# Hybrid attention and expert-mixture layers, then windowed attention and convolutional feed-forward

A Trainium2 kernel in raw Bass, and a series of changes to it. Each change is traced through the code, then its result is given.

The sync engine streams weight chunks through a six-slot `ring`; each DMA into a slot raises that slot's `full` semaphore by 16, and each chunk consumed by the tensor engine raises `multiplied` by one. After 48 modulation chunks, two layers run gated linear attention, latent attention and a 16-expert mixture, followed by windowed attention, two feed-forward blocks and a gated short convolution. The tensor engine accumulates into four two-bank PSUM pairs, `PA` to `PD`, and the scalar and vector engines exchange intermediates through blocks of `AR` and `XH`. In the expert loop the scalar engine writes `Silu` of the gate into one of two `SG` buffers, the vector engine multiplies it by the up result in `PB`, and the tensor engine applies the down weights. Every hand-over between engines is a counted semaphore wait, with loop-scaled counts inside each `Fori`.

## The inputs

The reference program's inputs, by name, type and shape:

~~~text
x: float32 [1, 256, 1024]
c: float32 [1, 1024]
positions: int32 [1, 256]
ada_w: float32 [2, 1024, 6144]
ada_b: float32 [2, 6144]
norm1_g: float32 [2, 1024]
w_in: float32 [2, 1024, 4768]
hg_lb_logits: float32 [2, 512]
hg_norm_g: float32 [2, 512]
q_norm_g: float32 [2, 384]
w_q_up: float32 [2, 384, 768]
kv_norm_g: float32 [2, 256]
w_kv_up: float32 [2, 256, 1024]
w_br_a: float32 [2, 512, 1024]
w_br_b: float32 [2, 512, 1024]
w_out: float32 [2, 1024, 1024]
norm2_g: float32 [2, 1024]
w_router: float32 [1024, 16]
router_bias: float32 [16]
w_gate: float32 [2, 16, 1024, 512]
w_up: float32 [2, 16, 1024, 512]
w_down: float32 [2, 16, 512, 1024]
final_g: float32 [1024]
c_2: float32 [1, 1024]
ctx_2: float32 [1, 256, 1024]
c_ctx_2: float32 [1024]
ada_w_2: float32 [2, 1024, 6144]
ada_b_2: float32 [2, 6144]
norm_mix_2: float32 [2, 1024]
norm_ffn_2: float32 [2, 1024]
ffn_w_up_2: float32 [2, 1024, 5632]
ffn_conv_2: float32 [2, 3, 5632]
ffn_w_down_2: float32 [2, 2816, 1024]
win_w_qkv_2: float32 [1, 1024, 1536]
win_q_norm_2: float32 [1, 64]
win_k_norm_2: float32 [1, 64]
win_sink_2: float32 [1, 16]
win_w_o_2: float32 [1, 1024, 1024]
sc_w_in_2: float32 [1, 1024, 3072]
sc_conv_2: float32 [1, 3, 1024]
sc_w_out_2: float32 [1, 1024, 1024]
ax_w_qkv_2: float32 [0, 1024, 1536]
ax_q_norm_2: float32 [0, 128]
ax_k_norm_2: float32 [0, 128]
ax_w_o_2: float32 [0, 1024, 1024]
ml_w_in_2: float32 [0, 1024, 3088]
ml_b_gate_2: float32 [0, 16]
ml_h_norm_2: float32 [0, 256]
ml_w_out_2: float32 [0, 1024, 1024]
~~~

## The kernel

This version passes the check below. Parts that the changes do not touch are left out, as marked.

~~~python
import concourse.bass as bass
from concourse import mybir
from contextlib import ExitStack
import numpy as np
F32 = mybir.dt.float32
I32 = mybir.dt.int32
ALU = mybir.AluOpType
ACT = mybir.ActivationFunctionType
AXX = mybir.AxisListType.X
P = 128
D = 1024
KT = D // P
S = 256
DEPTH = 2
EPS = 1e-6
RING, CHUNK = 6, 4096
HG_HEADS, HG_D, CH = 4, 128, 64
MLA_HEADS, NOPE, ROPE, MLA_V = 8, 64, 32, 64
DQK = NOPE + ROPE
QL, KVL = 384, 256
NE, NG, EG, DE = 16, 4, 4, 512
WH, WKV, WHD = 16, 4, 64
FF = 2816
FT = FF // P
LEVELS = (32, 16, 8, 4, 2, 1, 0)
C_ID, C_ONE, C_INV, C_PR, C_MM, N_C1 = np.cumsum([0, 128, 128, 1, 32, 384]).tolist()
C_LV = N_C1
C_RT = C_LV + 64 * len(LEVELS)
C1_OVER = C_PR
D_B64, D_P64, D_SEL, D_COS, D_SIN, D_WM, N_C2 = np.cumsum([0, 128, 128, 256, 256, 256, 512]).tolist()
V_NG = 0
V_FIN = V_NG + 64
V_HG = V_FIN + 8
V_CL = V_HG + 8
V_LB = V_CL + 10
V_RB = V_LB + 8
V_C = V_RB + 16
V_ADAB = V_C + 32
V_WQ = V_ADAB + 192
V_WK = V_WQ + 1
V_SINK = V_WK + 1
V_FC = V_SINK + 16
V_SC = V_FC + 264
N_V = V_SC + 24
LAYER1 = 64
ADA = 48
def stack_program(nc, T, out):
    ctx = ExitStack()
    with ctx:
        def sb(name, shape, dt=F32):
            return ctx.enter_context(nc.sbuf_tensor(name, shape, dt))
        def sem(name):
            return ctx.enter_context(nc.semaphore(name))
        ring = [sb(f"ring{i}", [P, CHUNK]) for i in range(RING)]
        XH = sb("XH", [P, 8192])
        AR = sb("AR", [P, 16 * 1024])
        CS = sb("CS", [P, C1_OVER + N_C2])
        VEC = sb("VEC", [P, N_V])
        WR = sb("WR", [P, KT, NE])
        CACT = sb("CACT", [P, 2, KT, 2])
        MOD = sb("MOD", [P, 2, DEPTH, 48, 2])
        COEF = sb("COEF", [P, 2, DEPTH, 2, KT, 2])
        RST = sb("RST", [P, 512])
        LB = sb("LB", [P, 2, 2, 4])
        SM = sb("SM", [P, 208])
        EPSC = sb("EPSC", [P, 1])
        pair = [ctx.enter_context(nc.psum_tensor(f"pair{i}", [P, 1024], F32)) for i in range(4)]
        PA, PB, PC, PD = [q[:, :] for q in pair]
        def blk(i, n=1024):
            return AR[:, i * 1024:i * 1024 + n]
# ... lines 71 to 73 left out
        F = [XH[:, 4096 + 1024 * i:5120 + 1024 * i] for i in range(4)]
        X2 = XH[:, 4096:8192].rearrange("p (t n) -> p t n", t=KT)
        H2 = XH[:, 0:4096].rearrange("p (t n) -> p t n", t=KT)
        SCO_, R_BI, R_RK, R_GE = [SM[:, 32 * i:32 * i + 32] for i in range(4)]
        R_GS, R_GR, R_GG = [SM[:, 128 + 8 * i:136 + 8 * i] for i in range(3)]
        R_DN = SM[:, 152:154]
        DEC, BLAST = SM[:, 156:172], SM[:, 172:188]
        NM, RSUM = SM[:, 188:196], SM[:, 196:204]
        WNM, WRS, WES = [SM[:, 8 * i:8 * i + 8].rearrange("p (a n) -> p a n", a=2) for i in range(3)]
        LVM = CS[:, C_LV:C_RT].bitcast(mybir.dt.bfloat16)
        RT = CS[:, C_RT:C_RT + 2 * S]
        KR = XH[64:96, 4096 + 1536:4096 + 1536 + S]
        LRS = F[3][:, 0:512].rearrange("p (a n) -> p a n", a=2)
        CVT = [AR[:, (12 + j) * 1024:(13 + j) * 1024].rearrange("p (h n) -> p h n", h=2) for j in range(2)]
        GU = [blk(12), blk(13)]
        POS, ANG, KK = [AR[0:DQK, 1024 * i:1024 * i + S] for i in range(3)]
        def h_count(n):
            return n + 1 if n < 4 else n
# ... lines 92 to 101 left out
        bra_mul brb_mul merged_ready
        rt_ready rt_sig comb_ready diag_ready cbc_ready cbc_copied sg_ready gu_ready he_ready acc_zero
        wq_copied wsum_ready wstd_ready wn_ready wrot_ready wroped k_dup kdup_copied wv_copied
        wsq_ready ot_ready ot_copied
        cv_mid cv_conv cv_silu ff_act gc_copied scv_ready sc_mid scz_ready""".split()
        s = {n: sem(n) for n in names}
        full = [sem(f"slot{i}_full") for i in range(RING)]
        block = ctx.enter_context(nc.Block())
        def first(l):
            return ADA + l * LAYER1
        HFc, HQc, HIc, HGc, L1c, L2c, GTc, QUc, KVc, BAc, BBc, WOc, MOEc = 0, 1, 2, 3, 4, 5, 6, 10, 11, 12, 13, 14, 16
        B2 = ADA + DEPTH * LAYER1
        WQKV, WWO, FF0 = B2, B2 + 3, B2 + 5
        FFC = 11 + 6
        SCI, SCO, FF1 = FF0 + FFC, FF0 + FFC + 6, FF0 + FFC + 8
        @block.sync
        def _(sp):
            def put(c, src, shape, i=0):
                if not isinstance(c, int) or c >= RING:
                    sp.wait_ge(s["multiplied"], i + (c - RING + 1))
                dst = ring[c % RING][:, 0:shape[0] * shape[1]].rearrange("p (t n) -> p t n", t=shape[0])
                sp.dma_start(dst, src).then_inc(full[c % RING], 16)
            def cols(w, a, n):
                return w[:, a:a + n].rearrange("(t p) n -> p t n", p=P)
            sp.dma_start(VEC[:, :], T["vec"]).then_inc(s["vec_in"], 16)
            sp.dma_start(CS[:, 0:N_C1], T["const1"]).then_inc(s["const1_in"], 16)
            sp.dma_start(LVM, T["levels"]).then_inc(s["levels_in"], 16)
            sp.dma_start(POS.bitcast(I32), T["pos"]).then_inc(s["pos_in"], 16)
            sp.dma_start(X1, T["x"].rearrange("(t p) n -> p t n", p=P)).then_inc(s["x_in"], 16)
            sp.dma_start(WR[:, :, :], T["w_router"].rearrange("(t p) n -> p t n", p=P)).then_inc(s["router_in"], 16)
            for a, w in enumerate((T["ada_w"], T["ada_w_2"])):
                for l in range(DEPTH):
                    for k in range(12):
                        put(24 * a + 12 * l + k, cols(w[l, :, :], 512 * k, 512), (8, 512))
            for l in range(DEPTH):
                c0, w_in = first(l), T["w_in"][l, :, :]
                put(c0 + HFc, cols(w_in, 512, 512), (8, 512))
                put(c0 + HQc, cols(w_in, 0, 512), (8, 512))
                put(c0 + HIc, cols(w_in, 1024, 512), (8, 512))
                put(c0 + HGc, cols(w_in, 1536, 512), (8, 512))
                put(c0 + L1c, cols(w_in, 2048, 512), (8, 512))
                put(c0 + L2c, cols(w_in, 2560, 160), (8, 160))
                for k in range(4):
                    put(c0 + GTc + k, cols(w_in, 2720 + 512 * k, 512), (8, 512))
                put(c0 + QUc, cols(T["w_q_up"][l, :, :], 0, 768), (3, 768))
                put(c0 + KVc, cols(T["w_kv_up"][l, :, :], 0, 1024), (2, 1024))
                put(c0 + BAc, cols(T["w_br_a"][l, :, :], 0, 1024), (4, 1024))
                put(c0 + BBc, cols(T["w_br_b"][l, :, :], 0, 1024), (4, 1024))
                for k in range(2):
                    put(c0 + WOc + k, cols(T["w_out"][l, :, :], 512 * k, 512), (8, 512))
                m0 = c0 + MOEc
                def expert(w, e, t):
                    return w[l, bass.ds(e, 1), :, :].rearrange("a (t p) n -> p (a t) n", p=P)
                put(m0, expert(T["w_gate"], 0, 8), (8, 512))
                put(m0 + 1, expert(T["w_up"], 0, 8), (8, 512))
                with sp.Fori(0, 7) as i:
                    for j in range(2):
                        c = m0 + 2 + 3 * j
                        put(c, expert(T["w_gate"], i * 2 + (1 + j), 8), (8, 512), i * 6)
                        put(c + 1, expert(T["w_up"], i * 2 + (1 + j), 8), (8, 512), i * 6)
                        put(c + 2, expert(T["w_down"], i * 2 + j, 4), (4, 1024), i * 6)
                put(m0 + 44, expert(T["w_gate"], 15, 8), (8, 512))
                put(m0 + 45, expert(T["w_up"], 15, 8), (8, 512))
                put(m0 + 46, expert(T["w_down"], 14, 4), (4, 1024))
                put(m0 + 47, expert(T["w_down"], 15, 4), (4, 1024))
                if l == DEPTH - 1:
                    sp.wait_ge(s["om_copied"], 3 * DEPTH)
                    sp.wait_ge(s["bra_mul"], 2 * DEPTH)
                    sp.dma_start(CS[:, C1_OVER:C1_OVER + N_C2], T["const2"]).then_inc(s["const2_in"], 16)
                    sp.dma_start(X2[:, :, S:2 * S], T["ctx"].rearrange("(t p) n -> p t n", p=P)).then_inc(s["ctx_in"], 16)
            for k in range(3):
                put(WQKV + k, cols(T["win_w_qkv"], 512 * k, 512), (8, 512))
            for k in range(2):
                put(WWO + k, cols(T["win_w_o"], 512 * k, 512), (8, 512))
            def ffn(c0, l):
                up = T["ffn_w_up"][l, :, :].rearrange("(t p) (h n) -> p t h n", p=P, h=2)
                for k in range(11):
                    c = c0 + k
                    sp.wait_ge(s["multiplied"], c - RING + 1)
                    dst = ring[c % RING][:, :].rearrange("p (t h n) -> p t h n", t=KT, h=2)
                    for h in range(2):
                        sp.dma_start(dst[:, :, h, :], up[:, :, h, 256 * k:256 * k + 256])\
                            .then_inc(full[c % RING], 8 * 2)
                dn = T["ffn_w_down"][l, :, :]
                for half in range(2):
                    for k, (a, n) in enumerate(((0, 8), (8, 8), (16, 6))):
                        put(c0 + 11 + 3 * half + k, cols(dn[a * P:(a + n) * P, :], 512 * half, 512), (n, 512))
            ffn(FF0, 0)
            for half in range(2):
                for k, part in enumerate((1, 2, 0)):
                    put(SCI + 3 * half + k, cols(T["sc_w_in"], 1024 * part + 512 * half, 512), (8, 512))
            for k in range(2):
                put(SCO + k, cols(T["sc_w_out"], 512 * k, 512), (8, 512))
            ffn(FF1, 1)
            sp.wait_ge(s["x_done"], 9)
            sp.dma_start(out.rearrange("(t p) n -> p t n", p=P), X2[:, :, 0:S]).then_inc(s["out_stored"], 16)
            sp.wait_ge(s["out_stored"], 16)
        def extra(c):
            n = 0
            for f in (FF0, FF1):
                n += sum(1 for k in range(f, f + 11) if k <= c and k % RING == c % RING)
            return n
        @block.tensor
        def _(pe):
            def arrived(c, i=0):
                pe.wait_ge(full[c % RING], i * 16 + 16 * (c // RING + 1 + extra(c)))
            def view(c, t, n):
                return ring[c % RING][:, 0:t * n].rearrange("p (t n) -> p t n", t=t)
            def mm(o, lhsT, rhs, start, stop, **kw):
                return pe.matmul(o, lhsT, rhs, start=start, stop=stop, **kw)
            def features(c, outs, rhs, n_k=KT, width=512, M=P, i=0):
                arrived(c, i)
                w = view(c, n_k, width)
                for m, o in enumerate(outs):
                    for t in range(n_k):
                        last = mm(o, w[:, t, m * M:m * M + M], rhs(t), t == 0, t == n_k - 1)
                return last
            def done(last):
                last.then_inc(s["multiplied"], 1)
            pe.wait_ge(s["const1_in"], 16)
            for a in range(2):
                if a == 0:
                    pe.wait_ge(s["cact_ready"], 1)
                with pe.Fori(0, 4) as i:
                    for k in range(RING):
                        pe.wait_ge(full[k], i * 16 + 16 * (4 * a + 1))
                        w = view(k, KT, 512)
                        for m in range(4):
                            col = (i + 4 * a) * 48 + (8 * k + 2 * m)
                            for t in range(KT):
                                last = mm(PA[:, bass.ds(col, 2)], w[:, t, m * P:m * P + P], CACT[:, a, t, :],
                                          t == 0, t == KT - 1)
                        done(last)
            def sums(n, H, N):
                pe.wait_ge(s["squares_ready"], n + 1)
                for t in range(KT):
                    last = mm(PD[:, 0:N], ones, H[:, t, :], t == 0, t == KT - 1)
                last.then_inc(s["sums_ready"], 1)
            def h_arrived(n):
                pe.wait_ge(s["h_act"], h_count(n))
                pe.wait_ge(s["h_dve"], h_count(n))
            def half(q, m, N=S):
                return q[:, m * N:m * N + N]
            for l in range(DEPTH):
                c0 = first(l)
                sums(2 * l, H1, S)
                h_arrived(2 * l)
                hk = lambda t: H1[:, t, :]
                done(features(c0 + HFc, [half(PA, m) for m in range(4)], hk))
                done(features(c0 + HQc, [half(PB, m) for m in range(4)], hk))
                arrived(c0 + HIc)
                w = view(c0 + HIc, KT, 512)
# ... lines 254 to 256 left out
                done(last)
                done(features(c0 + HGc, [half(PD, m) for m in range(4)], hk))
                pe.wait_ge(s["hf_sig"], l + 1)
                done(features(c0 + L1c, [half(PA, m) for m in range(4)], hk))
                pe.wait_ge(s["hq_silu"], l + 1)
                arrived(c0 + L2c)
                w = view(c0 + L2c, KT, 160)
                for t in range(KT):
                    mm(PB[:, 0:S], w[:, t, 0:P], hk(t), t == 0, t == KT - 1)
                for t in range(KT):
                    last = mm(PB[64:96, 512:512 + S], w[:, t, P:160], hk(t), t == 0, t == KT - 1)
                done(last)
                pe.wait_ge(s["v_copied"], l + 1)
                done(features(c0 + GTc, [half(PC, m) for m in range(4)], hk))
                pe.wait_ge(s["lat1_copied"], l + 1)
                pe.wait_ge(s["lat2_copied"], l + 1)
# ... lines 273 to 278 left out
                last.then_inc(s["lat_sums"], 1)
                done(features(c0 + GTc + 1, [half(PA, m) for m in range(4)], hk))
                done(features(c0 + GTc + 2, [half(PB, m) for m in range(4)], hk))
                pe.wait_ge(s["gates_act"], 4 * l + 1)
                done(features(c0 + GTc + 3, [half(PC, m) for m in range(4)], hk))
                KD, KDT = blk(7), F[2]
# ... lines 285 to 289 left out
                QE = [blk(5), blk(0)]
                KE = [blk(6), blk(1)]
# ... lines 292 to 306 left out
                VT = blk(9)
# ... lines 308 to 318 left out
                ST = XH[:, 2048:2048 + 1536]
# ... lines 320 to 322 left out
                ATT, QB = blk(10), blk(8)
# ... lines 324 to 331 left out
                CL = XH[:, 4096:4096 + 1280].rearrange("p (t n) -> p t n", t=5)
# ... lines 333 to 359 left out
                QH = AR[:, 4 * 1024:4 * 1024 + 9 * S]
# ... lines 361 to 367 left out
                KH = AR[:, 7 * 1024:9 * 1024].rearrange("p (h n) -> p h n", h=8)
# ... lines 369 to 371 left out
                def scores(u):
                    qb, h0, nh, nk = units[u]
                    o = PA if u % 2 == 0 else PC
                    for h in range(nh):
                        last = mm(o[:, h * nk:h * nk + nk], Q3[0:DQK, h0 + h, qb * P:qb * P + P],
                                  KH[0:DQK, h0 + h, 0:nk], True, True)
                    last.then_inc(s["sc_ready"], 1)
# ... lines 379 to 406 left out
                OA = F[3].rearrange("p (t n) -> p t n", t=4)
                OM = blk(2).rearrange("p (t n) -> p t n", t=4)
                pe.wait_ge(s["sm_max"], 3 * l + 3)
                done(features(c0 + BAc, [half(PA if m < 4 else PB, m % 4) for m in range(8)],
                              lambda t: OA[:, t, :], 4, 1024))
                pe.wait_ge(s["om_copied"], 3 * l + 3)
                done(features(c0 + BBc, [half(PC if m < 4 else PD, m % 4) for m in range(8)],
                              lambda t: OM[:, t, :], 4, 1024))
                MG = AR[:, 12 * 1024:14 * 1024].rearrange("p (t n) -> p t n", t=8)
                pe.wait_ge(s["merged_ready"], l + 1)
                done(features(c0 + WOc, [half(PA, m) for m in range(4)], lambda t: MG[:, t, :]))
                done(features(c0 + WOc + 1, [half(PB, m) for m in range(4)], lambda t: MG[:, t, :]))
                n = 2 * l + 1
                sums(n, H1, S)
                h_arrived(n)
                pe.wait_ge(s["router_in"], 16)
                for m in range(2):
                    for t in range(KT):
                        last = mm(PD[:, 512 + NE * m:512 + NE * m + NE], H1[:, t, m * P:m * P + P], WR[:, t, :],
                                  t == 0, t == KT - 1)
                last.then_inc(s["rt_ready"], 1)
                m0 = c0 + MOEc
                HE = [AR[:, (6 + j) * 1024:(7 + j) * 1024].rearrange("p (t n) -> p t n", t=4) for j in range(2)]
                def gate(c, e, i=0, wait=True):
                    if wait:
                        pe.wait_ge(s["sg_ready"], i * 2 + (16 * l + e))
                    done(features(c, [half(PA, m) for m in range(4)], hk, i=i))
                def up(c, e, i=0, wait=True):
                    if wait:
                        pe.wait_ge(s["gu_ready"], i * 2 + (16 * l + e))
                    done(features(c, [half(PB, m) for m in range(4)], hk, i=i))
                def down(c, e, i=0, parity=0):
                    arrived(c, i)
                    pe.wait_ge(s["he_ready"], i * 2 + (16 * l + e + 1))
                    w = view(c, 4, 1024)
                    for m in range(8):
                        for t in range(4):
                            last = mm(half(PC if m < 4 else PD, m % 4), w[:, t, m * P:m * P + P], HE[parity][:, t, :],
                                      False, False, skip_group_check=True)
                    done(last)
                gate(m0, 0, wait=False)
                up(m0 + 1, 0, wait=False)
                for g in range(4):
                    for m in range(2):
                        pe.wait_ge(s["diag_ready"], 8 * l + 2 * g + m + 1)
                        if g >= 1 and m == 0:
                            pe.wait_ge(s["cbc_copied"], 4 * l + g)
                        mm(PC[:, 512 * m:512 * m + 512], ones, blk(9 + m, 512), True, True).then_inc(s["cbc_ready"], 1)
# ... lines 455 to 457 left out
                for q in (PC, PD):
                    for m in range(2):
                        mm(q[:, 512 * m:512 * m + 512], blk(11, 128), XH[:, 2048:2560], True, False, skip_group_check=True)
                with pe.Fori(0, 7) as i:
                    for j in range(2):
                        c = m0 + 2 + 3 * j
# ... lines 464 to 475 left out
            def banks(n0):
                return [(PA, PB, PC, PD)[(n0 + k) // 2 % 4][:, ((n0 + k) % 2) * 512:((n0 + k) % 2) * 512 + 512]
                        for k in range(4)]
            h2k = lambda t: H2[:, t, :]
            done(features(WQKV, banks(0), h2k))
            done(features(WQKV + 1, banks(4), h2k))
            pe.wait_ge(s["wq_copied"], 2)
            arrived(WQKV + 2)
# ... lines 484 to 491 left out
            QT = [AR[:, k * 1024:k * 1024 + 1024] for k in range(5)]
# ... lines 493 to 512 left out
            KDUP = AR[:, 5 * 1024:7 * 1024].rearrange("p (g n) -> p g n", g=4)
            WV = blk(7).rearrange("p (t n) -> p t n", t=4)
            Q2 = AR[:, 0:4096].rearrange("p (t n) -> p t n", t=8)
            units = [(t, k) for t in range(8) for k in range(3)]
            def wscores(u):
# ... lines 518 to 520 left out
                if u >= 2:
                    pe.wait_ge(s["sm_max"], 3 * DEPTH + u - 1)
                if kind < 2:
                    lo = 64 * kind
# ... lines 525 to 534 left out
            def wweighted(u):
                t, kind = units[u]
                g = t // 2
                pe.wait_ge(s["p_ready"], 3 * DEPTH + u + 1)
                if u >= 1:
                    pe.wait_ge(s["pt_ready"], 3 * DEPTH + u)
                pr = blk(12 + u % 2)
                for m in range(8):
# ... lines 543 to 548 left out
                last.then_inc(s["p_turned"], 1)
                pe.wait_ge(s["pt_ready"], 3 * DEPTH + u + 1)
                pt = blk(14 + u % 2)
                o = PD[:, 512 * (t % 2):512 * (t % 2) + 512]
# ... lines 553 to 571 left out
            OT = AR[:, 8 * 1024:12 * 1024].rearrange("p (t n) -> p t n", t=8)
            pe.wait_ge(s["ot_copied"], 8)
            done(features(WWO, banks(0), lambda t: OT[:, t, :]))
            done(features(WWO + 1, banks(4), lambda t: OT[:, t, :]))
            def ffn(l, c0, n, H, N):
                sums(n, H, N)
# ... lines 578 to 592 left out
                A = AR[:, 0:22 * N].rearrange("p (t n) -> p t n", n=N)
# ... lines 594 to 607 left out
            HL = XH[:, 0:2048].rearrange("p (t n) -> p t n", t=8)
# ... lines 609 to 611 left out
            for hf in range(2):
                if hf:
                    pe.wait_ge(s["gc_copied"], 1)
                done(features(SCI + 3 * hf, [half(PA, m) for m in range(4)], hl))
                if hf:
                    pe.wait_ge(s["scv_ready"], 1)
                done(features(SCI + 3 * hf + 1, [half(PB, m) for m in range(4)], hl))
                done(features(SCI + 3 * hf + 2, [half((PC, PD)[hf], m) for m in range(4)], hl))
            Z = AR[:, 0:2048].rearrange("p (t n) -> p t n", t=8)
            pe.wait_ge(s["scz_ready"], 2)
            done(features(SCO, [half(PA, m) for m in range(4)], lambda t: Z[:, t, :]))
            done(features(SCO + 1, [half(PB, m) for m in range(4)], lambda t: Z[:, t, :]))
            ffn(1, FF1, 8, HL, S)
        @block.scalar
        def _(act):
            steps = [0]
            def step(ins):
                steps[0] += 1
                ins.then_inc(s["act_step"], 1)
            def settle():
                act.wait_ge(s["act_step"], steps[0])
            def multiplied(c):
                act.wait_ge(s["multiplied"], c + 1)
            A = act.activation
# ... lines 636 to 641 left out
            def squares(n, X, H):
                if n == 0:
                    act.wait_ge(s["x_in"], 16)
                else:
                    act.wait_ge(s["x_done"], n)
                if n == 5:
                    act.wait_ge(s["ctx_in"], 16)
                A(H, X, ACT.Square).then_inc(s["squares_ready"], 1)
# ... lines 650 to 663 left out
            EE = blk(4)
            for l in range(DEPTH):
# ... lines 666 to 676 left out
                SQ = AR[:, 4 * 1024:4 * 1024 + 1280]
# ... lines 678 to 712 left out
                QH = AR[:, 4 * 1024:4 * 1024 + 9 * S]
# ... lines 714 to 722 left out
                def soft(u, nh, nk):
                    act.wait_ge(s["sm_max"], 3 * l + u + 1)
                    pr = blk(10)
                    for h in range(nh):
                        ins = A(pr[:, h * nk:h * nk + nk], pr[:, h * nk:h * nk + nk], ACT.Exp,
                                bias=NM[:, h:h + 1], accum_out=RSUM[:, h:h + 1])
                    ins.then_inc(s["sm_exp"], 1)
                def turned(u):
                    act.wait_ge(s["p_turned"], 3 * l + u + 1)
                    A(blk(0), PB, ACT.Copy).then_inc(s["pt_ready"], 1)
# ... lines 733 to 738 left out
                        o_, i_ = OMf[:, :, 0:P], PD.rearrange("p (t n) -> p t n", t=4)[:, :, 0:P]
                    else:
                        o_ = OMf[:, 2 * u - 2:2 * u, P:2 * P]
                        i_ = PD.rearrange("p (t n) -> p t n", t=4)[:, 2 * u - 2:2 * u, P:2 * P]
                    A(o_, i_, ACT.Copy).then_inc(s["om_copied"], 1)
                norm(2 * l + 1, X1, H1, S, 0, l, 1, 1)
                act.wait_ge(s["rt_ready"], l + 1)
                A(SCO_, PD[:, 512:512 + 2 * NE], ACT.Sigmoid).then_inc(s["rt_sig"], 1)
                m0 = c0 + MOEc
                SG = [blk(4), blk(5)]
                multiplied(m0)
                A(SG[0], PA, ACT.Silu).then_inc(s["sg_ready"], 1)
                CB = AR[:, 0:4096].rearrange("p (e t) -> p e t", e=16)
                for g in range(4):
                    act.wait_ge(s["cbc_ready"], 8 * l + 2 * g + 2)
                    for m in range(2):
                        ins = A(CB[:, 4 * g:4 * g + 4, m * P:m * P + P],
                                PC[:, 512 * m:512 * m + 512].rearrange("p (e t) -> p e t", e=4), ACT.Copy)
                    ins.then_inc(s["cbc_copied"], 1)
                with act.Fori(0, 7) as i:
                    for j in range(2):
                        act.wait_ge(s["gu_ready"], i * 2 + (16 * l + 1 + j))
                        act.wait_ge(s["multiplied"], i * 6 + (m0 + 2 + 3 * j + 1))
                        A(SG[(1 + j) % 2], PA, ACT.Silu).then_inc(s["sg_ready"], 1)
                multiplied(m0 + 44)
                act.wait_ge(s["gu_ready"], 16 * l + 14)
                A(SG[1], PA, ACT.Silu).then_inc(s["sg_ready"], 1)
            squares(4, X1, H1)
            act.wait_ge(s["sums_ready"], 5)
            A(RST[:, 0:S], PD[:, 0:S], ACT.Sqrt, scale=1.0 / D, bias=EPSC[:, 0:1]).then_inc(s["std_ready"], 1)
            norm(5, X2, H2, 512, 1, 0, 0, 2)
            QT = [AR[:, k * 1024:k * 1024 + 1024] for k in range(5)]
            pairs = [(PA, WQKV), (PB, WQKV), (PC, WQKV + 1), (PD, WQKV + 1), (PA, WQKV + 2)]
            for u in range(4):
                multiplied(pairs[u][1])
                A(QT[u], pairs[u][0], ACT.Copy).then_inc(s["wq_copied"], 1)
            multiplied(WQKV + 2)
            A(blk(7), PB, ACT.Copy).then_inc(s["wv_copied"], 1)
            A(QT[4], PA, ACT.Copy).then_inc(s["wq_copied"], 1)
            del pairs
            def wsquare(u):
                act.wait_ge(s["wq_copied"], u + 1)
                if u >= 2:
                    act.wait_ge(s["wsum_ready"], u - 1)
                A(XH[:, 2048 * (u % 2):2048 * (u % 2) + 1024], QT[u], ACT.Square).then_inc(s["wsq_ready"], 1)
# ... lines 784 to 795 left out
            def wsoft(u):
                t, kind = u // 3, u % 3
                act.wait_ge(s["sm_max"], 3 * DEPTH + u + 1)
                pr = blk(12 + u % 2)
                if kind < 2:
# ... lines 801 to 814 left out
            OT = AR[:, 8 * 1024:12 * 1024].rearrange("p (t n) -> p t n", t=8)
            wsoft(0)
            for u in range(24):
                if u + 1 < 24:
                    wsoft(u + 1)
                act.wait_ge(s["p_turned"], 3 * DEPTH + u + 1)
                if u >= 2:
                    act.wait_ge(s["ot_ready"], u - 1)
# ... lines 823 to 829 left out
            def bank(k):
                return (PA, PB, PC, PD)[k // 2][:, (k % 2) * 512:(k % 2) * 512 + 512]
# ... lines 832 to 834 left out
                    b0 = (4 * ((j // 2) % 2) + 2 * (j % 2))
                    multiplied(c0 + j // 2)
                    tmp = CVT[j % 2]
                    if j >= 2:
                        act.wait_ge(s["ff_act"], 22 * l + j - 1)
                    for h in range(2):
                        w1 = VEC[:, V_FC + 132 * l + 44 + 22 * h + j:V_FC + 132 * l + 44 + 22 * h + j + 1]
                        A(tmp[:, h, 0:N], bank(b0 + h)[:, 0:N], ACT.Copy, scale=w1).then_inc(s["cv_mid"], 1)
                    act.wait_ge(s["cv_conv"], 2 * (22 * l + j) + 1)
                    A(tmp[:, 0, 0:N], tmp[:, 0, 0:N], ACT.Silu).then_inc(s["cv_silu"], 1)
            ffn(0, FF0, 6, X2, H2, 512)
            HL = XH[:, 0:2048].rearrange("p (t n) -> p t n", t=8)
            XL = X2[:, :, 0:S]
            norm(7, XL, HL, S, 1, 1, 0, 1)
            GC, CV = blk(2), blk(3)
            for hf in range(2):
                if hf:
                    act.wait_ge(s["scv_ready"], 1)
                multiplied(SCI + 3 * hf)
                A(GC, PA, ACT.Copy).then_inc(s["gc_copied"], 1)
                act.wait_ge(s["scv_ready"], hf + 1)
                if hf:
                    act.wait_ge(s["scz_ready"], 1)
                for m in range(4):
                    w1 = VEC[:, V_SC + 8 + 4 * hf + m:V_SC + 8 + 4 * hf + m + 1]
                    ins = A(blk(5)[:, m * S:m * S + S], CV[:, m * S:m * S + S], ACT.Copy, scale=w1)
                ins.then_inc(s["sc_mid"], 1)
            ffn(1, FF1, 8, XL, HL, S)
        @block.vector
        def _(dve):
            steps = [0]
            def step(ins):
                steps[0] += 1
                ins.then_inc(s["dve_step"], 1)
            def settle():
                dve.wait_ge(s["dve_step"], steps[0])
            def link(ins):
                step(ins)
                settle()
            def multiplied(c):
                dve.wait_ge(s["multiplied"], c + 1)
            V = dve
            V.memset(EPSC[:, :], EPS)
            V.wait_ge(s["vec_in"], 16)
# ... lines 879 to 917 left out
            COS, SIN = RT[64:96, 0:S], RT[64:96, S:2 * S]
# ... lines 919 to 922 left out
            for a in range(2):
                for l in range(DEPTH):
                    for k in range(2):
                        g0 = V_NG + ((a * 2 + l) * 2 + k) * 8
# ... lines 927 to 931 left out
            def norm(n, X, H, N, a, l, which, ws):
                V.wait_ge(s["std_ready"], n + 1)
                link(V.reciprocal(RST[:, 0:N], RST[:, 0:N]))
                r = RST[:, 0:N].rearrange("p (a n) -> p a n", a=1).to_broadcast([P, KT, N])
                V.tensor_tensor(H, X, r, ALU.mult).then_inc(s["scaled_ready"], 1)
                V.wait_ge(s["scaled_ready"], h_count(n))
                for t in range(4, 8):
                    for w in range(ws):
                        sl = H[:, t, w * S:w * S + S]
                        ins = V.tensor_scalar(sl, sl, COEF[:, a, l, which, t, w:w + 1],
                                              MOD[:, a, l, 24 * which + t, w:w + 1], ALU.mult, ALU.add)
                ins.then_inc(s["h_dve"], 1)
            def residual(X, ts, a, l, col, w=0):
                for n, (t, q) in enumerate(ts):
                    ins = V.scalar_tensor_tensor(X[:, t, :], q, MOD[:, a, l, col + t, w:w + 1], X[:, t, :], ALU.mult, ALU.add)
                return ins
            EE = blk(4)
            T = blk(11)
            MK = float(2.0 ** 64 - 2.0 ** 40)
            for l in range(DEPTH):
# ... lines 952 to 968 left out
                B = blk(2)
# ... lines 970 to 976 left out
                CL = XH[:, 4096:4096 + 1280].rearrange("p (t n) -> p t n", t=5)
# ... lines 978 to 983 left out
                def diff(n):
                    hs = LEVELS[n]
                    nb = 1024 // (2 * hs)
                    b3 = B.rearrange("p (c n) -> p c n", n=2 * hs)
                    e3 = EE.rearrange("p (c n) -> p c n", n=2 * hs)
                    ref = b3[:, :, hs - 1:hs].to_broadcast([P, nb, hs])
                    if n == 0:
                        V.wait_ge(s["lat_sums"], l + 1)
                    else:
                        V.wait_ge(s["lvl_qk"], 6 * l + n)
                    V.tensor_tensor(e3[:, :, hs:2 * hs], b3[:, :, hs:2 * hs], ref, ALU.subtract)
                    V.tensor_tensor(e3[:, :, 0:hs], ref, b3[:, :, 0:hs], ALU.subtract).then_inc(s["lvl_diff"], 1)
                def qk(n):
                    if n >= 1:
                        V.wait_ge(s["lvl_score"], 7 * l + n)
                    V.wait_ge(s["lvl_exp"], 6 * l + n + 1)
                    V.tensor_tensor(blk(5), blk(0), EE, ALU.mult)
                    V.tensor_tensor(blk(6), blk(1), EE, ALU.mult).then_inc(s["lvl_qk"], 1)
# ... lines 1002 to 1021 left out
                for n in range(6):
                    if n < 5:
                        diff(n + 1)
                        if n == 1:
                            V.wait_ge(s["u_ready"], l + 1)
                            V.wait_ge(s["dec_ready"], l + 1)
                            ST = XH[:, 2048:2048 + 1536]
# ... lines 1029 to 1053 left out
                QH = AR[:, 4 * 1024:4 * 1024 + 9 * S].rearrange("p (h n) -> p h n", h=9)
                KH = AR[:, 7 * 1024:9 * 1024].rearrange("p (h n) -> p h n", h=8)
# ... lines 1056 to 1059 left out
                def wide(a, n):
                    return a.rearrange("p (a n) -> p a n", a=1).to_broadcast([ROPE, n, S])
# ... lines 1062 to 1106 left out
                def rank(val, rk, ge, q, n):
                    link(V.memset(rk, 0.0))
                    for d in range(1, n):
                        lo, hi = val[:, :, 0:n - d], val[:, :, d:n]
                        g_ = ge[:, :, 0:n - d]
                        link(V.tensor_tensor(g_, lo, hi, ALU.is_ge))
                        link(V.tensor_tensor(rk[:, :, d:n], rk[:, :, d:n], g_, ALU.add))
                        link(V.tensor_scalar(g_, g_, -1.0, 1.0, ALU.mult, ALU.add))
                        link(V.tensor_tensor(rk[:, :, 0:n - d], rk[:, :, 0:n - d], g_, ALU.add))
# ... lines 1116 to 1141 left out
                SG, HE = [blk(4), blk(5)], [blk(6), blk(7)]
                def weigh(e, i, j, loop):
                    cu = m0 + 1 if e == 0 else (m0 + 45 if e == 15 else m0 + 2 + 3 * (e - 1) + 1)
                    V.wait_ge(s["multiplied"], i * 6 + (cu + 1))
                    V.wait_ge(s["sg_ready"], i * 2 + (16 * l + e + 1))
                    V.tensor_tensor(GU[j], SG[j], PB, ALU.mult).then_inc(s["gu_ready"], 1)
                    V.wait_ge(s["gu_ready"], i * 2 + (16 * l + e + 1))
                    cb = AR[:, bass.ds((i * 2 + e) * S, S)] if loop else AR[:, e * S:e * S + S]
                    V.tensor_tensor(HE[j].rearrange("p (t n) -> p t n", t=4), GU[j].rearrange("p (t n) -> p t n", t=4),
                                    cb.rearrange("p (a n) -> p a n", a=1).to_broadcast([P, 4, S]), ALU.mult)\
                        .then_inc(s["he_ready"], 1)
# ... lines 1153 to 1171 left out
            QT = [AR[:, k * 1024:k * 1024 + 1024] for k in range(5)]
# ... lines 1173 to 1183 left out
            def finish_softmax(u):
                nb = 2 if u % 3 < 2 else 4
                V.wait_ge(s["sm_exp"], 3 * DEPTH + u + 1)
                link(V.tensor_tensor(WRS[:, u % 2, 0:nb], WRS[:, u % 2, 0:nb], WES[:, u % 2, 0:nb], ALU.add))
                link(V.reciprocal(WRS[:, u % 2, 0:nb], WRS[:, u % 2, 0:nb]))
                p3 = blk(12 + u % 2).rearrange("p (b k) -> p b k", b=nb)
                V.tensor_tensor(p3, p3, WRS[:, u % 2, 0:nb].rearrange("p (b a) -> p b a", a=1)
                                .to_broadcast([P, nb, 1024 // nb]), ALU.mult).then_inc(s["p_ready"], 1)
            for u in range(24):
# ... lines 1193 to 1195 left out
                nb = 2 if kind < 2 else 4
                V.wait_ge(s["sc_ready"], 3 * DEPTH + u + 1)
                if u >= 2:
                    V.wait_ge(s["p_turned"], 3 * DEPTH + u - 1)
                if kind < 2:
                    o3, p3_ = o.rearrange("p (b k) -> p b k", b=2), pr.rearrange("p (b k) -> p b k", b=2)
# ... lines 1202 to 1219 left out
            def bank(k):
                return (PA, PB, PC, PD)[k // 2][:, (k % 2) * 512:(k % 2) * 512 + 512]
# ... lines 1222 to 1225 left out
            def ffn(l, c0, n, X, H, N):
                norm(n, X, H, N, 1, l, 1, N // S)
                A = AR[:, 0:22 * N].rearrange("p (t n) -> p t n", n=N)
# ... lines 1229 to 1249 left out
            HL = XH[:, 0:2048].rearrange("p (t n) -> p t n", t=8)
            XL = X2[:, :, 0:S]
            norm(7, XL, HL, S, 1, 1, 0, 1)
            GC, CV, CM = blk(2), blk(3), blk(5)
            for hf in range(2):
                multiplied(SCI + 3 * hf + 1)
                V.wait_ge(s["gc_copied"], hf + 1)
                V.tensor_tensor(CV, GC, PB, ALU.mult).then_inc(s["scv_ready"], 1)
                V.wait_ge(s["sc_mid"], hf + 1)
                for m in range(4):
                    wc = V_SC + 4 * hf + m
# ... lines 1261 to 1266 left out
                multiplied(SCI + 3 * hf + 2)
                V.tensor_tensor(AR[:, 1024 * hf:1024 * hf + 1024], CM, (PC, PD)[hf], ALU.mult).then_inc(s["scz_ready"], 1)
            multiplied(SCO + 1)
            residual(XL, [(m, (PA, PB)[m // 4][:, (m % 4) * S:(m % 4) * S + S]) for m in range(8)], 1, 1, 16)\
                .then_inc(s["x_done"], 1)
            ffn(1, FF1, 8, XL, HL, S)
def level_masks():
    s_, t_ = np.arange(P)[:, None], np.arange(P)[None, :]
    out = [(s_ // (2 * h) == t_ // (2 * h)) & (s_ % (2 * h) < h) & (t_ % (2 * h) >= h) if h else s_ == t_ for h in LEVELS]
    return np.concatenate(out, 1).astype(np.float32)
def constants():
# ... lines 1278 to 1300 left out
    c2[:, D_COS:D_COS + S] = np.tile(np.cos(ang), (4, 1))
    c2[:, D_SIN:D_SIN + S] = np.tile(np.sin(ang), (4, 1))
# ... lines 1303 to 1306 left out
def packed(i):
    def fm(a):
        a = np.asarray(a)
        return np.moveaxis(a.reshape(a.shape[:-1] + (a.shape[-1] // P, P)), -1, 0).reshape(P, -1)
    out = [fm(i["norm1_g"][0]), fm(i["norm2_g"][0]), fm(i["norm1_g"][1]), fm(i["norm2_g"][1]),
# ... lines 1312 to 1314 left out
           fm(i["hg_lb_logits"]), np.tile(i["router_bias"][None, :], (P, 1))]
    for pair in ((i["c"][0], i["c"][0]), (i["c_2"][0], i["c_ctx_2"])):
        out.append(np.stack([fm(v) for v in pair], -1).reshape(P, -1))
    out += [fm(i["ada_b"]), fm(i["ada_b_2"]),
            np.tile(i["win_q_norm_2"][0], 2)[:, None], np.tile(i["win_k_norm_2"][0], 2)[:, None],
            np.tile(i["win_sink_2"], (P, 1)), fm(i["ffn_conv_2"]), fm(i["sc_conv_2"][0])]
    return np.ascontiguousarray(np.concatenate(out, 1))
WEIGHTS = ["ada_w", "ada_w_2", "w_in", "w_q_up", "w_kv_up", "w_br_a", "w_br_b", "w_out", "w_router", "w_gate", "w_up",
# ... lines 1323 to 1325 left out
def kernel(**inputs):
# ... lines 1327 to 1337 left out
    a["pos"] = np.tile(i["positions"].astype(np.int32), (DQK, 1))
    nc = _bacc.Bacc("TRN2", target_bir_lowering=False, num_devices=1)
    arrays, aps = {}, {}
    for n, v in a.items():
        v = np.ascontiguousarray(v)
        arrays["in_" + n] = v
        aps[n] = nc.dram_tensor("in_" + n, v.shape, mybir.dt.from_np(v.dtype), kind="ExternalInput").ap()
    out = nc.dram_tensor("out_0", (D, S), F32, kind="ExternalOutput").ap()
# ... lines 1346 to 1349 left out
~~~

## The check

Each version is built for the chip and then run in the instruction-level simulator with its race detector on. The run must end, and the outputs must be finite and agree with the reference within bounds. A version can fail by a data race (a PSUM bank conflict among them), a semaphore race, a deadlock, NaN or inf, wrong values, a read of memory that it has not written, or a refusal by the build. The simulator fills memory that was never written with NaN and refuses most reads of bytes that still belong to an earlier tile.

## Change 1, to the kernel above

~~~diff
--- before.py
+++ after.py
@@ -130,9 +130,18 @@
             sp.dma_start(X1, T["x"].rearrange("(t p) n -> p t n", p=P)).then_inc(s["x_in"], 16)
             sp.dma_start(WR[:, :, :], T["w_router"].rearrange("(t p) n -> p t n", p=P)).then_inc(s["router_in"], 16)
             for a, w in enumerate((T["ada_w"], T["ada_w_2"])):
-                for l in range(DEPTH):
+                with sp.Fori(0, DEPTH) as l:
                     for k in range(12):
-                        put(24 * a + 12 * l + k, cols(w[l, :, :], 512 * k, 512), (8, 512))
+                        c = 24 * a + k
+                        if a:
+                            sp.wait_ge(s["multiplied"], l * 12 + (c - RING + 1))
+                        elif k >= RING:
+                            sp.wait_ge(s["multiplied"], l * 12 + (k - RING + 1))
+                        else:
+                            sp.wait_ge(s["multiplied"], l * (12 - RING + k + 1))
+                        sp.dma_start(ring[k % RING][:, :].rearrange("p (t n) -> p t n", t=KT),
+                                     w[bass.ds(l, 1), :, 512 * k:512 * k + 512].rearrange("a (t p) n -> p (a t) n", p=P))\
+                            .then_inc(full[k % RING], 16)
             for l in range(DEPTH):
                 c0, w_in = first(l), T["w_in"][l, :, :]
                 put(c0 + HFc, cols(w_in, 512, 512), (8, 512))
@@ -757,7 +766,10 @@
                     ins.then_inc(s["cbc_copied"], 1)
                 with act.Fori(0, 7) as i:
                     for j in range(2):
-                        act.wait_ge(s["gu_ready"], i * 2 + (16 * l + 1 + j))
+                        if j == 1:
+                            act.wait_ge(s["gu_ready"], i * 2 + (16 * l + 1))
+                        else:
+                            act.wait_ge(s["gu_ready"], i * 2 + 16 * l)
                         act.wait_ge(s["multiplied"], i * 6 + (m0 + 2 + 3 * j + 1))
                         A(SG[(1 + j) % 2], PA, ACT.Silu).then_inc(s["sg_ready"], 1)
                 multiplied(m0 + 44)
~~~

The sync engine's loading of the `ada_w` and `ada_w_2` chunks becomes a `Fori` over the layers with its own `multiplied` waits, and the scalar engine's `gu_ready` wait in the expert loop drops by one. Two things are to be checked: whether each rolled `multiplied` wait holds a load until its `ring` slot has been consumed, and whether `SG[(1 + j) % 2]` has been read before it is rewritten.

`ring` has 6 slots and each consumed chunk adds one to `multiplied`, so chunk n may replace chunk n - 6 once the count is n - 5. For `a = 1`, n is 24 + 12l + k and `l * 12 + (c - RING + 1)` equals n - 5. For `a = 0` and `k >= RING` the wait is 12l + k - 5, again n - 5. For smaller `k` it is l * (7 + k): 0 while the slot is unused, then 7 + k for n = 12 + k. Since 12 and 24 are multiples of 6, `k % RING` names the right slot. The Trainium skill's TensorE page has matmuls complete in program order, so every load is held long enough.

Expert e = 2i + 1 + j is written to `SG[(1 + j) % 2]`, whose previous expert in the layer is e - 2; expert 1 has none, and in layer 1 its wait of 16 covers all of layer 0. `weigh` reads `SG[j]` in the multiply that increments `gu_ready`, then awaits that count, so counts follow expert order. Expert e - 2 supplies count 16l + e - 1. Both branches ask for exactly that, 2i + 1 or 2i above 16l, so the buffer has been read.

Verdict: it passes the check.

Result: the version passed the check.

## Change 2, on top of change 1

~~~diff
--- before.py
+++ after.py
@@ -439,7 +439,7 @@
                 def gate(c, e, i=0, wait=True):
                     if wait:
                         pe.wait_ge(s["sg_ready"], i * 2 + (16 * l + e))
-                    done(features(c, [half(PA, m) for m in range(4)], hk, i=i))
+                    done(features(c, [half(PA, m) for m in range(4)], hk, i=i * 6))
                 def up(c, e, i=0, wait=True):
                     if wait:
                         pe.wait_ge(s["gu_ready"], i * 2 + (16 * l + e))
~~~

In `gate`, the iteration value handed to `features`, and from there to `arrived`, becomes `i * 6` instead of `i`. Two things are to be checked: whether the `full[c % RING]` count that `gate` awaits in each iteration is one the loads reach at that point, and whether the `multiplied` waits in `put` can still be met while the tensor engine stands at that wait.

`arrived` awaits `i * 16 + 16 * (c // RING + 1 + extra(c))`. One trip of the expert loop loads six chunks, one per slot, so a slot's `full` rises by 16 a trip. In layer 0 `m0` is 64, and the gate at `j = 0` has `c` = 66, slot 0, with `extra(66)` = 0. Trip 0 awaits 192, which the twelve loads of chunks 0, 6, ..., 66 supply. Trip 1 needs chunk 72, whose landing makes 208. With `i * 6` the gate awaits 96 + 192 = 288, which is eighteen loads, up to chunk 102.

The next load into slot 0 is chunk 78, issued in trip 2, where `put` awaits `multiplied` at 12 + 61 = 73. The 73rd increment belongs to the gate of chunk 72: the scalar engine awaits the same 73 before reading that gate's `PA`. The gate's `done` follows its `arrived` wait.

So `multiplied` stays at 72 and slot 0 at 208. The tensor engine needs 288 from the sync engine, and the sync engine needs 73 from the tensor engine; neither can advance.

Verdict: it deadlocks.

Result: the version deadlocked.

~~~text
DeadlockException: Deadlock detected!
simulate(): machine quiescent with 41 timeline(s) still parked — deadlock:
  core 0 I-2140: parked on DeviceAcquire { device: Engine { engine: PE, component: WAIT_STAGE }, role: OTHER, parts: DeviceParts { mask: 65535, mode: 0 } }
  core 0 I-2140: parked on SemWait { wait: SyncWait { sync_type: semaphore, id: 207, ant_name: Some("slot0_full"), wait_mode: sem_ge_reg, wait_value: None, wait_reg: Some("PE_tmp_2137") }, receive_overhead_ns: 29 }
  core 0 I-2141: parked on DeviceAcquire { device: Engine { engine: PE, component: WAIT_STAGE }, role: OTHER, parts: DeviceParts { mask: 65535, mode: 0 } }
  core 0 I-2142: parked on DeviceAcquire { device: Engine { engine: PE, component: WAIT_STAGE }, role: OTHER, parts: DeviceParts { mask: 65535, mode: 0 } }
[cut]
~~~

## Change 3, on top of change 1

~~~diff
--- before.py
+++ after.py
@@ -766,10 +766,7 @@
                     ins.then_inc(s["cbc_copied"], 1)
                 with act.Fori(0, 7) as i:
                     for j in range(2):
-                        if j == 1:
-                            act.wait_ge(s["gu_ready"], i * 2 + (16 * l + 1))
-                        else:
-                            act.wait_ge(s["gu_ready"], i * 2 + 16 * l)
+                        act.wait_ge(s["gu_ready"], i * 2 + (16 * l + 1 + j))
                         act.wait_ge(s["multiplied"], i * 6 + (m0 + 2 + 3 * j + 1))
                         A(SG[(1 + j) % 2], PA, ACT.Silu).then_inc(s["sg_ready"], 1)
                 multiplied(m0 + 44)
~~~

The scalar engine's `gu_ready` wait in the expert loop is again one formula, `i * 2 + (16 * l + 1 + j)`, one higher than the two-branch form it replaces. Two things are to be checked: whether the vector engine can reach that `gu_ready` count without the `sg_ready` increment that follows the wait, and whether the count covers the last read of `SG[(1 + j) % 2]` before it is rewritten.

Take expert e = 2i + 1 + j, so the wait asks for `gu_ready` at 16l + e. That increment comes from `weigh` of expert e - 1, which needs `sg_ready` at 16l + e and the up chunk of expert e - 1. The `sg_ready` count is supplied by the `Silu` of expert e - 1, already issued ahead of this wait; for e = 1 it is the `SG[0]` write before the loop. That expert's `up` needs `gu_ready` only at 16l + e - 1, from `weigh` of expert e - 2. Nothing in this chain needs the `sg_ready` increment that follows the wait, so each count is reachable.

`SG[(1 + j) % 2]` alternates, so from e = 2 on the write for expert e replaces the value of expert e - 2. Its reader is `V.tensor_tensor(GU[j], SG[j], PB, ALU.mult)`, whose completion supplies count 16l + e - 1. `weigh` then awaits its own `gu_ready` count before going on, so increments come in expert order. A count of 16l + e therefore includes that read and the next expert's as well, and the rewrite follows both.

Verdict: it passes the check.

Result: the version passed the check.

## Change 4, to the kernel above

~~~diff
--- before.py
+++ after.py
@@ -853,8 +853,6 @@
                 multiplied(SCI + 3 * hf)
                 A(GC, PA, ACT.Copy).then_inc(s["gc_copied"], 1)
                 act.wait_ge(s["scv_ready"], hf + 1)
-                if hf:
-                    act.wait_ge(s["scz_ready"], 1)
                 for m in range(4):
                     w1 = VEC[:, V_SC + 8 + 4 * hf + m:V_SC + 8 + 4 * hf + m + 1]
                     ins = A(blk(5)[:, m * S:m * S + S], CV[:, m * S:m * S + S], ACT.Copy, scale=w1)
~~~

The scalar engine no longer waits for `scz_ready` before its second-half copies from `CV` into `blk(5)`. Two things are to be checked: whether the `scv_ready` wait for `hf + 1` also orders those copies after the vector engine's first-half read of `CM`, and whether it orders them after the second-half write of `CV`.

In the first half the vector engine reads `CM`, which is `blk(5)`, in the multiply that increments `scz_ready`. In program order the second half's `V.tensor_tensor(CV, GC, PB, ALU.mult)` comes after it on the same queue and supplies the second `scv_ready` increment. The queue is strict FIFO, so the later operation completes after the earlier one. The second `scv_ready` increment fires when the later operation completes. With `hf` = 1 the scalar engine awaits `scv_ready` at 2, so the first-half read of `CM` is over before any copy touches `blk(5)`.

`scv_ready` gets one increment per half, and it is attached to the `tensor_tensor` that writes `CV`. A count of 2 can be reached only when the second write has completed. All four copies over `m` stand after `act.wait_ge(s["scv_ready"], hf + 1)`, so each reads the second-half `CV`. The removed wait ordered nothing more, and the tensor engine's own wait for `scz_ready` at 2 is untouched.

Verdict: it passes the check.

Result: the version passed the check.

## Change 5, on top of change 1

~~~diff
--- before.py
+++ after.py
@@ -865,8 +865,6 @@
                 multiplied(SCI + 3 * hf)
                 A(GC, PA, ACT.Copy).then_inc(s["gc_copied"], 1)
                 act.wait_ge(s["scv_ready"], hf + 1)
-                if hf:
-                    act.wait_ge(s["scz_ready"], 1)
                 for m in range(4):
                     w1 = VEC[:, V_SC + 8 + 4 * hf + m:V_SC + 8 + 4 * hf + m + 1]
                     ins = A(blk(5)[:, m * S:m * S + S], CV[:, m * S:m * S + S], ACT.Copy, scale=w1)
~~~

The scalar engine's `scz_ready` wait ahead of the second-half writes to `blk(5)` is deleted, leaving the `scv_ready` wait before them. Two things are to be checked: whether the second `sc_mid` increment still follows copies that read the second-half `CV`, and whether the first-half multiply that reads `CM` has finished when `blk(5)` is written again.

`sc_mid` is incremented once per half, by `ins`, the last of the four copies over `m`. In the second half all four stand behind `act.wait_ge(s["scv_ready"], hf + 1)`, which asks for 2. The only increments of `scv_ready` are attached to the vector engine's writes of `CV`, one per half, so 2 means the second write has completed. The scalar queue is FIFO, so the increment taking `sc_mid` from 1 to 2 comes from a copy behind that wait. The vector engine's `V.wait_ge(s["sc_mid"], hf + 1)` therefore still sees second-half data.

The first-half multiply that reads `CM` increments `scz_ready`, and it precedes the second-half `CV` write in the vector engine's program. The vector queue is strict FIFO, so the multiply completes before the later `CV` write does. When `scv_ready` reaches 2, the later `CV` write is complete and the multiply has read all 1024 columns of `CM`. The scalar engine's second-half writes of `blk(5)` come after that count, so no read is overtaken.

Verdict: it passes the check.

Result: the version passed the check.

## Change 6, to the kernel above

~~~diff
--- before.py
+++ after.py
@@ -757,7 +757,10 @@
                     ins.then_inc(s["cbc_copied"], 1)
                 with act.Fori(0, 7) as i:
                     for j in range(2):
-                        act.wait_ge(s["gu_ready"], i * 2 + (16 * l + 1 + j))
+                        if j == 1:
+                            act.wait_ge(s["gu_ready"], i * 2 + (16 * l + 1))
+                        else:
+                            act.wait_ge(s["gu_ready"], i * 2 + 16 * l)
                         act.wait_ge(s["multiplied"], i * 6 + (m0 + 2 + 3 * j + 1))
                         A(SG[(1 + j) % 2], PA, ACT.Silu).then_inc(s["sg_ready"], 1)
                 multiplied(m0 + 44)
~~~

The scalar engine's `gu_ready` wait in the expert loop is split by `j` into two branches, each asking for one increment fewer than before. Two things are to be checked: whether the lowered count still covers the vector engine's last read of the `SG` buffer about to be overwritten, and whether the `multiplied` wait alone ensures that `PA` holds the gate result of the expert being read.

For expert e = 2i + 1 + j the scalar engine writes `SG[(1 + j) % 2]`, which last held expert e - 2. `weigh` reads `SG[j]` in the multiply carrying the `gu_ready` increment and then awaits its own count, so increments come in expert order and expert e - 2 supplies 16l + e - 1. With `j == 1`, e is 2i + 2 and the wait is 16l + 2i + 1; with `j == 0`, e is 2i + 1 and the wait is 16l + 2i. Both equal 16l + e - 1, so the needed read is included. Expert 1 has no earlier expert using `SG[1]` in its layer; in layer 1 its wait of 16 covers all of layer 0, and the layer's attention uses of `blk(5)` precede the `cbc_ready` matmuls awaited before the loop.

`PA` is written in this loop by `gate`, while `up` uses `PB` and `down` uses `PC` and `PD`. The wait `i * 6 + (m0 + 2 + 3 * j + 1)` is the gate chunk's index plus one, and matmuls complete in program order, so expert e's result is there. The next `gate` awaits `sg_ready` at 16l + e + 1, which is this very `Silu`. `PA` thus holds expert e's gate during the read, without `gu_ready`.

Verdict: it passes the check.

Result: the version passed the check.
